# A change to a kernel

A Trainium2 kernel in Tile. Each change is traced through the code before it is run; then its result is given, and at the end why.

## The inputs

From the reference program:

~~~python
D_MODEL = 1024
BATCH = 1
SEQ = 1024
DEPTH = 2
GRID_W = 64
CTX_LEN = 256
HEAD_DIM = 64
ROPE_THETA = 10000.0
Q_BLOCK = 128
MLA_HEADS = 8
MLA_Q_RANK = 256
MLA_KV_RANK = 128
MLA_NOPE = 64
MLA_ROPE = 32
MLA_V = 64
SWA_HEADS = 8
SWA_KV_HEADS = 2
SWA_GROUP = SWA_HEADS // SWA_KV_HEADS
WINDOW = 128
DIFF_HEADS = D_MODEL // (2 * HEAD_DIM)
D_FF = 2816
ALPHA = (2 * DEPTH) ** 0.25
BETA = (8 * DEPTH) ** -0.25
LN_EPS = 1e-5
RMS_EPS = 1e-6
NEG_INF = -1e30
N_EVEN = (DEPTH + 1) // 2
N_ODD = DEPTH // 2
EVEN_Q_SIZES = (MLA_Q_RANK, SWA_HEADS * HEAD_DIM)
EVEN_KV_SIZES = (MLA_KV_RANK, MLA_ROPE, SWA_KV_HEADS * HEAD_DIM, SWA_KV_HEADS * HEAD_DIM)
EVEN_Q_COLS = sum(EVEN_Q_SIZES)
EVEN_IN = EVEN_Q_COLS + sum(EVEN_KV_SIZES)
EVEN_OUT = MLA_HEADS * MLA_V + SWA_HEADS * HEAD_DIM
DIFF_QK_COLS = DIFF_HEADS * 2 * HEAD_DIM
ODD_IN = 3 * DIFF_QK_COLS
ODD_OUT = DIFF_HEADS * 2 * HEAD_DIM
kernel_name = "hybrid_mla_swa_diffattn_dit_block"
~~~

The reference program's inputs, by name, type and shape:

~~~text
x: float32 [1, 1024, 1024]
c: float32 [1, 1024]
ctx: float32 [1, 256, 1024]
c_ctx: float32 [1024]
w_mod: float32 [2, 1024, 6144]
b_mod: float32 [2, 6144]
ln1_g: float32 [2, 1024]
ln1_b: float32 [2, 1024]
ln2_g: float32 [2, 1024]
ln2_b: float32 [2, 1024]
ffn_w_gate: float32 [2, 1024, 2816]
ffn_w_up: float32 [2, 1024, 2816]
ffn_conv_w: float32 [2, 3, 2816]
ffn_conv_b: float32 [2, 2816]
ffn_w_down: float32 [2, 2816, 1024]
ab_w_in: float32 [1, 1024, 1184]
mla_q_norm: float32 [1, 256]
mla_w_qb: float32 [1, 256, 768]
mla_kv_norm: float32 [1, 128]
mla_w_kvb: float32 [1, 128, 1024]
swa_sink: float32 [1, 8]
ab_w_out: float32 [1, 1024, 1024]
diff_w_in: float32 [1, 1024, 3072]
diff_lam_q1: float32 [1, 64]
diff_lam_k1: float32 [1, 64]
diff_lam_q2: float32 [1, 64]
diff_lam_k2: float32 [1, 64]
diff_subln_g: float32 [1, 128]
diff_w_out: float32 [1, 1024, 1024]
~~~

## The kernel

This version passes the check below. Parts that the changes do not touch are left out, as marked.

~~~python
# ... lines 1 to 5 stand in the diff
import concourse.tile as tile
from concourse import mybir
from concourse.bass_utils import run_bass_kernel_spmd
F32 = mybir.dt.float32
F32R = mybir.dt.float32r
AF = mybir.ActivationFunctionType
ALU = mybir.AluOpType
AX = mybir.AxisListType
P = 128
D = 1024
KT = D // P
SEQ = 1024
CTX = 256
TOK = SEQ + CTX
GRID_W = 64
# ... lines 21 to 28 left out
TT = [(0, 512), (512, 512), (1024, 256)]
SWAP16 = [(j + 16) % 32 for j in range(32)]
# ... lines 31 to 40 left out
V_N = V_LAM + 256
class Net:
# ... lines 43 to 49 stand in the diff
    def pool(self, name, bufs=1, side="left", psum=False):
        kw = dict(space=bass.MemoryType.PSUM) if psum else dict(side=side, reuse_waits="tile")
        return self.tc.alloc_tile_pool(name=name, bufs=bufs, **kw)
    def t(self, pool, shape, dtype=F32, tag=None, bufs=None):
        return pool.tile(shape, dtype, name=self.name(tag), tag=tag, **({} if bufs is None else dict(bufs=bufs)))
    def load(self, out, in_):
        self.nc.sync.dma_start(out, in_)
    def fetch(self, out, in_):
        self.nc.gpsimd.dma_start(out, in_)
    def hi(self, out, src):
        self.nc.scalar.activation(out, src, AF.Copy)
    def lo(self, out, src, hi, eng=None):
        (eng or self.nc.gpsimd).tensor_tensor(out, src, hi.bitcast(F32), op=ALU.subtract)
    def mm(self, out, lhsT, rhs, start, stop):
        self.nc.tensor.matmul(out, lhsT, rhs, start=start, stop=stop)
    def gemm3(self, out, pairs):
        n = len(pairs)
        for i, (wh, wl, xh, xl) in enumerate(pairs):
            self.mm(out, wh, xh, i == 0, False)
            self.mm(out, wh, xl, False, False)
            self.mm(out, wl, xh, False, i == n - 1)
    def consts(self):
        nc, ins = self.nc, self.ins
# ... lines 73 to 91 left out
        self.siluc = self.t(p, [P, KT, 32], tag="siluc")
        nc.vector.memset(self.siluc[:, :, :], 0.0)
# ... lines 94 to 100 stand in the diff
                c0 = 2048 * g + 512 * j
# ... lines 102 to 110 stand in the diff
        for c in range(2):
            o = self.modv[l][:, 16 * g : 16 * g + 16, c].rearrange("p (j t) -> p t j", j=4)
            i = pt.rearrange("p t (j r) -> p t j r", j=4)[:, :, :, c]
# ... lines 114 to 119 stand in the diff
        return self.sc1[l][:, 8 * which : 8 * which + 8, c]
    def weight(self, pool, src, n=1024, tag="w", rbufs=3, sbufs=2, rtag="wraw"):
        raw = self.t(pool, [P, n], tag=rtag, bufs=rbufs)
        self.load(raw[:, :], src)
        h = self.t(pool, [P, n], F32R, tag=tag + "h", bufs=sbufs)
        l = self.t(pool, [P, n], F32R, tag=tag + "l", bufs=sbufs)
        self.hi(h[:, :], raw[:, :])
        self.lo(l[:, :], raw[:, :], h[:, :])
        return h, l
# ... lines 129 to 139 stand in the diff
        nc = self.nc
        w = ps.shape[-1]
        h = self.t(tmp, [P, 512], F32R, tag="sph", bufs=2)
        l = self.t(tmp, [P, 512], F32R, tag="spl", bufs=2)
        h, l = h[:rows, :w], l[:rows, :w]
        if table is None:
# ... lines 146 to 155 stand in the diff
                    nc.sync.dma_start(part, y[64 * i : 64 * i + 64, :].bitcast(F32))
            else:
                nc.sync.dma_start(d, y.bitcast(F32))
    def rstd(self, tmp, ms, n, mul, eps):
# ... lines 160 to 165 left out
    def spread(self, tmp, ppool, ptag, r, nb):
# ... lines 167 to 170 left out
        bc = self.t(ppool, [P, 512], tag=ptag)
# ... lines 172 to 174 left out
    def rms(self, tmp, ppool, ptag, src, g, out_h, out_l):
        nc = self.nc
        n = len(src)
        st = self.t(ppool, [P, 512], tag=ptag)
        for t0, w in TT:
            sq = self.t(tmp, [P, 512], tag="sq", bufs=2)
# ... lines 181 to 189 left out
        for t0, w in TT:
            bc = self.spread(tmp, ppool, ptag, r[:, t0 // P : (t0 + w) // P], w // P)
            for i in range(n):
                y = self.t(tmp, [P, 512], tag="rmsy", bufs=2)
                nc.vector.scalar_tensor_tensor(y[:, :w], src[i][:, t0 : t0 + w], g[:, i : i + 1], bc[:, :w],
# ... lines 195 to 200 stand in the diff
            ps = self.t(ppool, [P, 512], tag=ptag)
            for k in range(KT):
                j = k % 4
                nc.tensor.matmul(ps[32 * j : 32 * j + 32, :w], self.ones[:, 0:32], src(k),
# ... lines 205 to 219 left out
        st = self.t(ppool, [P, 512], tag=ptag)
# ... lines 221 to 223 left out
        bc = self.spread(tmp, ppool, ptag, r[:, :nb], nb)
        for k in range(KT):
            nc.vector.tensor_tensor(acc[:, k, :w], acc[:, k, :w], bc[:, :w], op=ALU.mult)
    def affine_parts(self, src, w, a, b, hh, hl, tmp, keep=None):
# ... lines 228 to 235 left out
    def ln_vec(self, l, i, b):
        c = V_LN + 32 * l + 16 * i + 8 * b
        return self.vecs[:, c : c + 8]
# ... lines 239 to 250 left out
    def __init__(self):
        self.at = {}
    def add(self, slot, kind, fn):
        self.at.setdefault(slot, {}).setdefault(kind, []).append(fn)
    def run(self, each=None):
        for slot in sorted(self.at):
            for kind in self.ORDER:
                for fn in self.at[slot].get(kind, ()):
                    fn()
            if each is not None:
                each()
def turn_over(N, ptiles, kts, pool, ppool, ptag, bufs, ptbufs):
    nc = N.nc
    ps = N.t(ppool, [P, 512], tag=ptag, bufs=bufs)
    n = 0
    for kc in kts:
        for pt in ptiles:
            nc.tensor.transpose(ps[:, n * P : (n + 1) * P], pt[:, kc : kc + P], N.ident[:, :])
            n += 1
    h = N.t(pool, [P, 512], F32R, tag="pth", bufs=ptbufs)
    l = N.t(pool, [P, 512], F32R, tag="ptl", bufs=ptbufs)
# ... lines 272 to 286 stand in the diff
        hl = N.t(N.ph, [P, KT, w], F32R, tag=f"hl{t}")
        c = t // 2
        src = N.ins["ctxT"] if c else N.ins["xT"]
        a, b = N.mod1(0, 1, c), N.mod(0, 0, c)
        for k in range(KT):
            x = N.t(N.sa, [P, 512], tag="x", bufs=3)
            N.load(x[:, :w], src[k * P : (k + 1) * P, t0 - 1024 * c : t0 - 1024 * c + w])
            y = N.t(N.sa, [P, 512], tag="affy", bufs=2)
            nc.gpsimd.tensor_scalar(y[:, :w], x[:, :w], a[:, k : k + 1], b[:, k : k + 1], op0=ALU.mult, op1=ALU.add)
            N.hi(hh[:, k, :], y[:, :w])
            N.lo(hl[:, k, :], y[:, :w], hh[:, k, :], eng=nc.vector)
# ... lines 298 to 304 stand in the diff
    return ps[:m, :w]
def even_project(N):
    nc, ins = N.nc, N.ins
    sa = N.sa
    dp = N.dram
    cos = N.t(sa, [P, SEQ], tag="cos")
    sin = N.t(sa, [P, SEQ], tag="sin")
    N.load(cos[:, :], ins["rope64"][0])
    N.load(sin[:, :], ins["rope64"][1])
    N.qs_d = [N.t(dp, [2, 2, 64, TOK], F32, tag=f"qs{i}") for i in range(4)]
    N.ks_d = [N.t(dp, [P, TOK], F32, tag=f"ks{x}") for x in "hl"]
    v32 = N.t(sa, [P, TOK], tag="v32")
# ... lines 317 to 326 stand in the diff
            N.spill(d[0][:, t0 : t0 + w], d[1][:, t0 : t0 + w], ps, sa, tab)
        return post
    def rotated_pair(d):
        def post(t, t0, w, ps):
            tab = (cos[:, t0 : t0 + w], sin[:, t0 : t0 + w], SWAP16) if t < 2 else None
            N.spill(*[tuple(d[i, x, :, t0 : t0 + w] for i in range(2)) for x in range(2)], ps, sa, tab)
        return post
    def plain(dst, m=P):
# ... lines 335 to 347 stand in the diff
        for v in range(2):
# ... lines 349 to 355 stand in the diff
        one(ins["w_in0"][i], 1024, plain(N.qa[i]))
def window_attention(N):
    nc, ins = N.nc, N.ins
    sb = N.pool("scratch_b", side="right")
    qq = N.pool("psum_b", psum=True, bufs=2)
    scale = 64.0 ** -0.5
# ... lines 362 to 368 left out
    ks, qs = [], []
    for v in range(2):
        pair = []
# ... lines 372 to 388 left out
    S = Slots()
    def group(s0, p0, v, q0, t, band):
        wb = P * len(band)
        st = N.t(sb, [P, 3, 4], tag="stat", bufs=4)
        scores, ptiles = {}, {}
# ... lines 394 to 417 left out
        def norm():
            nc.vector.tensor_tensor(st[:, 1, :], st[:, 1, :], st[:, 2, :], op=ALU.add)
            nc.vector.reciprocal(st[:, 2, :], st[:, 1, :])
            for g in range(4):
                p = ptiles[g][:, : 256 + wb]
                nc.gpsimd.tensor_scalar(p, p, st[:, 2, g : g + 1], 1.0, op0=ALU.mult, op1=ALU.mult)
        S.add(s0 + 6, "vector", norm)
        kts = [(0, 8), (P, 9)] + [(256 + i * P, b[1]) for i, b in enumerate(band)]
        parts, acc = {}, []
        def turn(i):
            parts[i] = turn_over(N, [ptiles[g] for g in range(4)], [kts[i][0]], sb, qq, "tp", 2, 3)
        def value(i):
            if i == 0:
                acc.append(N.t(qq, [P, 512], tag="o", bufs=2))
            o, w = acc[0], N.vs[:, kts[i][1], v, :]
            for x in range(2):
                N.mm(o[:, :], w, parts[i][x][:, :], i + x == 0, i == len(kts) - 1 and x == 1)
        def end():
# ... lines 436 to 440 left out
            c0 = q0 - TT[t][0]
# ... lines 442 to 444 left out
        for i in range(len(kts)):
            S.add(p0 + i, "turn", lambda i=i: turn(i))
            S.add(p0 + i + 1, "value", lambda i=i: value(i))
        S.add(p0 + len(kts) + 1, "end", end)
    starts, at = [], 10
    for v, q0, t, band in groups:
        starts.append(at)
# ... lines 452 to 459 stand in the diff
    nc, ins = N.nc, N.ins
    sc = N.pool("scratch_c", side="right")
    qq = N.pool("psum_c", psum=True, bufs=3)
    dp = N.dram
    cos = N.t(sc, [P, SEQ], tag="cos")
    sin = N.t(sc, [P, SEQ], tag="sin")
    N.load(cos[:, :], ins["rope32"][0])
    N.load(sin[:, :], ins["rope32"][1])
    N.qn_d = [N.t(dp, [P, 2, TOK], F32, tag=f"qn{i}") for i in range(6)]
    N.kn_d = [N.t(dp, [P, 2, TOK], F32, tag=f"kn{i}") for i in range(4)]
    N.kr_d = N.t(dp, [32, 2, TOK], F32, tag="kr")
# ... lines 471 to 476 left out
    for t, (t0, w) in enumerate(TT):
        src = N.kr[:32, t0 : t0 + w]
# ... lines 479 to 493 left out
        ps = N.t(qq, [P, 512], tag="acc", bufs=5)
        c = slice(b * P, (b + 1) * P)
        N.gemm3(ps[:, :], [(kvn[0][0][:, c], kvn[1][0][:, c], kvb[0][:, 512:1024], kvb[1][:, 512:1024])])
        src = ps.rearrange("p (h e) -> p h e", h=8)
        hi, lo = N.vm[:, b, :, 0:64], N.vm[:, b, :, 64:128]
        nc.scalar.activation(hi, src, AF.Copy)
        nc.vector.tensor_tensor(lo, src, hi.bitcast(F32), op=ALU.subtract)
    for i in range(4):
        for t, (t0, w) in enumerate(TT):
# ... lines 503 to 507 left out
        for t, (t0, w) in enumerate(TT):
# ... lines 509 to 516 left out
def latent_attention(N):
    nc = N.nc
    sd = N.pool("scratch_d", side="right")
    qq = N.pool("psum_d", psum=True, bufs=2)
    scale = 96.0 ** -0.5
    S = Slots()
    heads = {}
# ... lines 524 to 536 left out
    def group(s0, p0, h, q0, lat):
        t = min(q0 // 512, 2)
        st = N.t(sd, [P, 6, 2], tag="stat", bufs=6)
        cell = {}
        def dots(ps, b, k0, n):
            q, k = heads[h]
            c = slice(q0 + P * b, q0 + P * b + P)
            for i, (x, y) in enumerate(((0, 0), (0, 1), (1, 0))):
                N.mm(ps, q[:, x, c], k[:, y, k0 : k0 + n], i == 0, i == 2)
        def context():
            sx = cell["sx"] = N.t(qq, [P, 2, CTX], tag="sx", bufs=1)
            for b in range(2):
                dots(sx[:, b, :], b, SEQ, CTX)
        def most_context():
            nc.vector.tensor_reduce(st[:, 0, :], cell["sx"][:, :, :], axis=AX.X, op=ALU.max)
# ... lines 552 to 554 left out
        def latent(b, j):
            if j == 0:
                cell[b] = N.t(qq, [P, 1024], tag="s", bufs=2)
            dots(cell[b][:, 512 * j : 512 * j + 512], b, 512 * j, 512)
# ... lines 559 to 573 left out
        def norm(b):
            r = st[:, 4, b : b + 1]
            if lat:
                nc.vector.tensor_tensor(r, r, st[:, 3, b : b + 1], op=ALU.add)
            nc.vector.reciprocal(st[:, 5, b : b + 1], r)
            p = cell["p", b][:, slice(0 if lat else SEQ, TOK)]
            nc.gpsimd.tensor_scalar(p, p, st[:, 5, b : b + 1], 1.0, op0=ALU.mult, op1=ALU.mult)
# ... lines 581 to 592 left out
        parts, acc = {}, []
        def turn(i):
            parts[i] = turn_over(N, [cell["p", 0], cell["p", 1]], [kts[2 * i] * P, kts[2 * i + 1] * P], sd, qq, "tp", 2, 3)
        def value(i):
            if i == 0:
                acc.append(N.t(qq, [P, 512], tag="o", bufs=1))
            for j in range(2):
                w = N.vm[:, kts[2 * i + j], h, :]
                for x in range(2):
                    N.mm(acc[0][:, :256], w, parts[i][x][:, 256 * j : 256 * j + 256], i + j + x == 0,
                         i == n - 1 and j + x == 2)
        def end():
            low = N.t(sd, [64, 256], tag="olow", bufs=2)
            nc.scalar.activation(low[:, :], acc[0][64:128, :256], AF.Copy)
            c0 = q0 - TT[t][0]
            nc.vector.tensor_tensor(N.oT[t][64 * (h % 2) : 64 * (h % 2) + 64, h // 2, c0 : c0 + 256],
                                    acc[0][0:64, :256], low[:, :], op=ALU.add)
# ... lines 610 to 614 left out
    for h in range(8):
        for i in range(4 if h < 7 else 0):
            S.add(at - lag + 4 + i, "pool", lambda h=h, i=i: fetch(h + 1, i))
# ... lines 618 to 630 stand in the diff
    aff = {c: N.ln_affine(se, l, 0, N.mod1(l, 4, c), N.mod(l, 3, c), f"aff{c}") for c in ((0, 1) if l == 0 else (0,))}
    N.h = [None] * 3
# ... lines 633 to 658 stand in the diff
    qq.release()
    se.release()
# ... lines 661 to 667 stand in the diff
    gpad = [N.t(sf, [P, width], tag=f"g{i}", bufs=1) for i in range(1)]
    spad = N.t(sf, [P, width], tag="s", bufs=1)
# ... lines 670 to 672 left out
        nc.vector.memset(spad[:, c : c + 1], 0.0)
    hidh = N.t(sf, [P, TOK], F32R, tag="hidh", bufs=1)
# ... lines 675 to 682 stand in the diff
        hh, hl = N.h[t]
# ... lines 684 to 690 stand in the diff
            for m in range(KT):
                ps = N.t(qq, [P, 512], tag="f")
                N.gemm3(ps[:, :w], [(wd[0][:, m * P : (m + 1) * P], wd[1][:, m * P : (m + 1) * P],
# ... lines 694 to 718 stand in the diff
        for t in tiles:
            w = TT[t][1]
# ... lines 721 to 789 stand in the diff
    nc.vector.tensor_tensor(prod[:, :, :], lv[:, :, 0, :], lv[:, :, 1, :], op=ALU.mult)
    nc.vector.tensor_reduce(lam[:, 0:2], prod[:, :, :], axis=AX.X, op=ALU.add)
    nc.scalar.activation(lam[:, 0:2], lam[:, 0:2], AF.Exp)
    nc.vector.tensor_tensor(lam[:, 2:3], lam[:, 0:1], lam[:, 1:2], op=ALU.subtract)
# ... lines 794 to 882 stand in the diff
    even_inputs(N)
    even_project(N)
    N.qq.release()
    N.sa.release()
    N.ph.release()
    po = N.pool("mixed")
    N.oT = [N.t(po, [P, KT, w], tag=f"oT{t}") for t, (_, w) in enumerate(TT)]
    window_attention(N)
    N.pvs.release()
    pv = N.pool("mla_values")
    N.vm = N.t(pv, [P, TOK // P, 8, P], F32R, tag="vm")
    latent_prepare(N)
# ... lines 895 to 917 stand in the diff
    rows = SEQ // GRID_W
    row = np.repeat(np.arange(rows), GRID_W).astype(np.float32)
    col = np.tile(np.arange(GRID_W), rows).astype(np.float32)
# ... lines 921 to 923 left out
    cos = np.concatenate([np.cos(ar), np.cos(ar), np.cos(ac), np.cos(ac)], -1)
    sin = np.concatenate([-np.sin(ar), np.sin(ar), -np.sin(ac), np.sin(ac)], -1)
# ... lines 926 to 975 left out
        "w_out0": mtiles(ab_w_out[0]),
# ... lines 977 to 979 left out
        "w_in1": mtiles(w1[:, :2048]),
        "w_v1": A(wv),
        "w_out1": mtiles(diff_w_out[0]),
# ... lines 983 to 986 left out
    ins = {k: nc.dram_tensor(k, v.shape, mybir.dt.from_np(v.dtype), kind="ExternalInput").ap() for k, v in arrays.items()}
    outs = {"yT": nc.dram_tensor("yT", (D, SEQ), F32, kind="ExternalOutput").ap()}
# ... lines 989 to 992 left out
~~~

## The check

Each version is built for the chip and then run in the instruction-level simulator with its race detector on. The run must end, and the outputs must be finite and agree with the reference within bounds. A version can fail by a data race, a semaphore race, a deadlock, NaN or inf, wrong values, a read of memory that it has not written, or a refusal by the build. The simulator fills memory that was never written with NaN and refuses most reads of bytes that still belong to an earlier tile. Tile gives a tile its slot at its first write; tiles of one tag take their slots in the order in which the code first writes them, while other ready work may be reordered; a deadlock over slots is found when the kernel is built.

## Change 1, to the kernel above

~~~diff
--- before.py
+++ after.py
@@ -1,5 +1,5 @@
+import itertools
 import math
-from contextlib import contextmanager
 import numpy as np
 import concourse.bacc as bacc
 import concourse.bass as bass
@@ -43,7 +43,7 @@
     def __init__(self, tc, ins, outs):
         self.tc, self.nc, self.ins, self.outs = tc, tc.nc, ins, outs
         self.uid = 0
-        self.dma_turn = 0
+        self.tb = 2
     def name(self, s):
         self.uid += 1
         return f"{s}_{self.uid}"
@@ -94,7 +94,8 @@
         nc.scalar.activation(self.siluc[:, :, 0:2], self.cvec[:, :, :], AF.Silu)
     def mod_group(self, l, g, wpool, ppool, ptag, bufs):
         nc = self.nc
-        ps = self.t(ppool, [P, 512], tag=ptag)
+        one = dict(bufs=1) if ptag == "mod" else {}
+        ps = self.t(ppool, [P, 512], tag=ptag, **one)
         for k in range(KT):
             for j in range(4):
                 w = self.t(wpool, [P, 512], tag="wm", bufs=bufs)
@@ -102,9 +103,11 @@
                 self.load(w[:, :], self.ins["w_mod"][l, k * P : (k + 1) * P, c0 : c0 + 512])
                 nc.tensor.matmul(ps[32 * j : 32 * j + 32, :], self.siluc[:, k, :], w[:, :],
                                  start=k == 0, stop=k == KT - 1, tile_position=(0, 32 * j))
+            if k < KT - 1:
+                yield
         rows = self.t(wpool, [P, 512], tag="row", bufs=1)
         nc.scalar.activation(rows[:, :], ps[:, :], AF.Copy)
-        pt = self.t(ppool, [P, 4, P], tag=ptag)
+        pt = self.t(ppool, [P, 4, P], tag=ptag, **one)
         for t in range(4):
             nc.tensor.transpose(pt[:, t, :], rows[:, t * P : (t + 1) * P], self.ident[:, :])
         b = self.vecs[:, V_BMOD + 48 * l + 16 * g : V_BMOD + 48 * l + 16 * g + 16]
@@ -114,6 +117,7 @@
             nc.vector.tensor_tensor(o, i, b.rearrange("p (j t) -> p t j", j=4), op=ALU.add)
         nc.vector.tensor_scalar(self.sc1[l][:, 16 * g : 16 * g + 16, :], self.modv[l][:, 16 * g : 16 * g + 16, :],
                                 1.0, None, op0=ALU.add)
+        yield
     def mod(self, l, which, c):
         return self.modv[l][:, 8 * which : 8 * which + 8, c]
     def mod1(self, l, which, c):
@@ -129,11 +133,9 @@
     def rope(self, out, ps, cos, sin, swap, tmp, rows=P):
         nc = self.nc
         w = ps.shape[-1]
-        x = self.t(tmp, [P, 512], tag="ropex", bufs=2)
-        r = self.t(tmp, [P, 512], tag="roper", bufs=2)
-        nc.scalar.activation(x[:rows, :w], ps, AF.Copy)
+        r = self.t(tmp, [P, 512], tag="roper", bufs=self.tb)
+        nc.vector.stream_shuffle(r[:rows, :w], ps, swap)
         nc.vector.tensor_tensor(out, ps, cos, op=ALU.mult)
-        nc.vector.stream_shuffle(r[:rows, :w], x[:rows, :w], swap)
         nc.gpsimd.tensor_tensor(r[:rows, :w], r[:rows, :w], sin, op=ALU.mult)
         nc.gpsimd.tensor_tensor(out, out, r[:rows, :w], op=ALU.add)
     def spill(self, dh, dl, ps, tmp, table=None, rows=P):
@@ -146,10 +148,10 @@
             nc.scalar.activation(h, ps, AF.Copy)
             nc.vector.tensor_tensor(l, ps, h.bitcast(F32), op=ALU.subtract)
         else:
-            y = self.t(tmp, [P, 512], tag="spy", bufs=2)
+            y = self.t(tmp, [P, 512], tag="spy", bufs=self.tb)
             self.rope(y[:rows, :w], ps, *table, tmp, rows)
             self.hi(h, y[:rows, :w])
-            self.lo(l, y[:rows, :w], h, eng=nc.vector)
+            self.lo(l, y[:rows, :w], h)
         for d, y in ((dh, h), (dl, l)):
             if isinstance(d, tuple):
                 for i, part in enumerate(d):
@@ -195,6 +197,9 @@
                                                op0=ALU.mult, op1=ALU.mult)
                 self.hi(out_h[i][:, t0 : t0 + w], y[:, :w])
                 self.lo(out_l[i][:, t0 : t0 + w], y[:, :w], out_h[i][:, t0 : t0 + w])
+    def parts(self, t):
+        pool = self.pctx if t == 2 else self.pbig
+        return [self.t(pool, [P, KT, TT[t][1]], F32R, tag=f"b{t}{x}") for x in "hl"]
     def norm(self, acc, w, tmp, ppool, ptag):
         nc = self.nc
         def total(src):
@@ -272,15 +277,14 @@
     nc.scalar.activation(h[:, : n * P], ps[:, : n * P], AF.Copy)
     nc.vector.tensor_tensor(l[:, : n * P], ps[:, : n * P], h[:, : n * P].bitcast(F32), op=ALU.subtract)
     return h, l
-def in_order(N):
-    e = mybir.EngineType
-    import contextlib; return contextlib.nullcontext()
 def even_inputs(N):
     nc = N.nc
     N.ph = N.pool("h0")
     N.sa = N.pool("scratch_a", side="right")
-    N.qq = N.pool("psum_a", psum=True, bufs=3)
-    N.mod_group(0, 0, N.sa, N.qq, "gen", 8)
+    N.qq = N.pool("psum_a", psum=True, bufs=1)
+    N.acc_tag = ("acc", 7)
+    for _ in N.mod_group(0, 0, N.sa, N.qq, "mod", 8):
+        pass
     N.h = []
     for t, (t0, w) in enumerate(TT):
         hh = N.t(N.ph, [P, KT, w], F32R, tag=f"hh{t}")
@@ -298,7 +302,7 @@
         N.h.append((hh, hl))
 def project(N, wh, wl, t, m=P):
     w = TT[t][1]
-    ps = N.t(N.qq, [P, 512], tag="acc", bufs=5)
+    ps = N.t(N.qq, [P, 512], tag=N.acc_tag[0], bufs=N.acc_tag[1])
     hh, hl = N.h[t]
     N.gemm3(ps[:m, :w], [(wh[:, k * m : (k + 1) * m], wl[:, k * m : (k + 1) * m], hh[:, k, :], hl[:, k, :])
                          for k in range(KT)])
@@ -317,10 +321,12 @@
     N.kva = N.t(N.pj, [P, TOK], tag="kva")
     N.kr = N.t(N.pj, [P, TOK], tag="kr")
     N.qa = [N.t(N.pj, [P, TOK], tag=f"qa{i}") for i in range(2)]
+    mods = itertools.chain(N.mod_group(0, 1, sa, N.qq, "mod", 8), N.mod_group(0, 2, sa, N.qq, "mod", 8))
     def one(src, n, post, m=P):
         wh, wl = N.weight(sa, src, n=n)
         for t, (t0, w) in enumerate(TT):
             post(t, t0, w, project(N, wh, wl, t, m))
+            next(mods, None)
     def rotated(d):
         def post(t, t0, w, ps):
             tab = (cos[:, t0 : t0 + w], sin[:, t0 : t0 + w], SWAP16) if t < 2 else None
@@ -335,13 +341,12 @@
         return lambda t, t0, w, ps: nc.scalar.activation(dst[:m, t0 : t0 + w], ps, AF.Copy)
     one(ins["w_in0"][7], 1024, rotated(N.ks_d))
     one(ins["w_in0"][8], 1024, plain(v32))
-    N.mod_group(0, 1, sa, N.qq, "gen", 8)
     for i in range(4):
         one(ins["w_in0"][2 + i], 1024, rotated_pair(N.qs_d[i]))
     N.vs = N.t(N.pvs, [P, TOK // P, 2, P], F32R, tag="vs")
     for b0 in range(0, TOK // P, 4):
         n = min(4, TOK // P - b0)
-        ps = N.t(N.qq, [P, 512], tag="gen")
+        ps = N.t(N.qq, [P, 512], tag="acc", bufs=7)
         for i in range(n):
             nc.tensor.transpose(ps[:, i * P : (i + 1) * P], v32[:, (b0 + i) * P : (b0 + i + 1) * P], N.ident[:, :])
         src = ps[:, : n * P].rearrange("p (n v e) -> p n v e", n=n, v=2)
@@ -349,7 +354,6 @@
             hi, lo = N.vs[:, b0 : b0 + n, v, 0:64], N.vs[:, b0 : b0 + n, v, 64:128]
             nc.scalar.activation(hi, src[:, :, v, :], AF.Copy)
             nc.vector.tensor_tensor(lo, src[:, :, v, :], hi.bitcast(F32), op=ALU.subtract)
-    N.mod_group(0, 2, sa, N.qq, "gen", 8)
     one(ins["w_in0"][6], 1024, plain(N.kva))
     one(ins["w_kr"], KT * 32, plain(N.kr, 32), 32)
     for i in range(2):
@@ -452,8 +456,7 @@
         at += max(4, 2 + len(band))
     for i, gr in enumerate(groups):
         group(starts[i] - 10, starts[i], *gr)
-    with in_order(N):
-        S.run()
+    S.run()
     qq.release()
     sb.release()
 def latent_prepare(N):
@@ -618,13 +621,12 @@
         for grp in range(5):
             group(at - lag - (0 if grp < 4 else 3), at, h, 256 * grp, grp < 4)
             at += 5 if grp < 4 else 1
-    with in_order(N):
-        for i in range(4):
-            fetch(0, i)
-        S.run()
+    for i in range(4):
+        fetch(0, i)
+    S.run()
     qq.release()
     sd.release()
-def mixer_out(N, l, wname, tiles, dest):
+def mixer_out(N, l, tiles):
     nc, ins = N.nc, N.ins
     se = N.pool("scratch_e")
     qq = N.pool("psum_e", psum=True, bufs=4)
@@ -633,26 +635,30 @@
     for t in tiles:
         t0, w = TT[t]
         c = t // 2
+        src = N.x1_d if l else N.ins["ctxT"] if c else N.ins["xT"]
+        N.load(N.acc[t][:, :, :], src[:, t0 - 1024 * c : t0 - 1024 * c + w].rearrange("(k p) n -> p k n", p=P))
         if l == 0:
-            src = N.ins["ctxT"] if c else N.ins["xT"]
-            N.load(N.acc[t][:, :, :], src[:, t0 - 1024 * c : t0 - 1024 * c + w].rearrange("(k p) n -> p k n", p=P))
             for k in range(KT):
                 nc.scalar.activation(N.acc[t][:, k, :], N.acc[t][:, k, :], AF.Copy, scale=ALPHA)
-        slot = {0: 1, 1: 1, 2: 2}[t]
-        sh, sl = [N.t(N.pbig, [P, KT, TT[slot][1]], F32R, tag=f"b{slot}{x}") for x in "hl"]
+        sh, sl = N.parts({0: 1, 1: 1, 2: 2}[t])
         for k in range(KT):
-            N.hi(sh[:, k, :w], N.oT[t][:, k, :])
-            N.lo(sl[:, k, :w], N.oT[t][:, k, :], sh[:, k, :w])
+            if l == 0:
+                o = N.oT[t][:, k, :]
+            else:
+                o = N.t(se, [P, 512], tag="o", bufs=4)
+                N.load(o[:, :], N.o1_d[k * P : (k + 1) * P, t0 : t0 + w])
+            N.hi(sh[:, k, :w], o)
+            N.lo(sl[:, k, :w], o, sh[:, k, :w])
         gate = N.mod(l, 2, c)
         for m in range(KT):
-            wh, wl = N.weight(se, ins[wname][m], sbufs=2, rbufs=2)
+            wh, wl = N.weight(se, ins[f"w_out{l}"][m], sbufs=2, rbufs=2)
             ps = N.t(qq, [P, 512], tag="acc", bufs=4)
             N.gemm3(ps[:, :w], [(wh[:, k * P : (k + 1) * P], wl[:, k * P : (k + 1) * P], sh[:, k, :w], sl[:, k, :w])
                                 for k in range(KT)])
             nc.vector.scalar_tensor_tensor(N.acc[t][:, m, :], ps[:, :w], gate[:, m : m + 1], N.acc[t][:, m, :],
                                            op0=ALU.mult, op1=ALU.add)
         N.norm(N.acc[t], w, se, qq, "gen")
-        hh, hl = [N.t(N.pbig, [P, KT, w], F32R, tag=f"b{t}{x}") for x in "hl"]
+        hh, hl = N.parts(t)
         v = aff[c]
         N.affine_parts(lambda k: N.acc[t][:, k, :w], w, v[:, 0, :], v[:, 1, :], hh, hl, se, keep=(v[:, 2, :], v[:, 3, :]))
         N.h[t] = (hh, hl)
@@ -661,7 +667,7 @@
 def conv_ffn(N, l, tiles):
     nc, ins = N.nc, N.ins
     sf = N.pool("scratch_f")
-    qq = N.pool("psum_f", psum=True, bufs=8)
+    qq = N.pool("psum_f", psum=True, bufs=7 if l == 0 else 8)
     lat_only = l == 1
     width = 1026 if lat_only else 1284
     base = [1, 513, 1027]
@@ -675,8 +681,6 @@
     hidl = N.t(sf, [P, TOK], F32R, tag="hidl", bufs=1)
     cw = lambda i, f: N.vecs[:, V_CW + 66 * l + 22 * i + f : V_CW + 66 * l + 22 * i + f + 1]
     cb = lambda f: N.vecs[:, V_CB + 22 * l + f : V_CB + 22 * l + f + 1]
-    if l == 0:
-        aff = {c: N.ln_affine(sf, 0, 1, N.mod1(1, 1, c), N.mod(1, 0, c), f"aff{c}") for c in (0, 1)} if False else None
     def gemm(wt, t):
         w = TT[t][1]
         ps = N.t(qq, [P, 512], tag="f")
@@ -684,7 +688,27 @@
         N.gemm3(ps[:, :w], [(wt[0][:, k * P : (k + 1) * P], wt[1][:, k * P : (k + 1) * P], hh[:, k, :w], hl[:, k, :w])
                             for k in range(KT)])
         return ps[:, :w]
-    def down(f, wd):
+    def finish(t):
+        w = TT[t][1]
+        c = t // 2
+        N.norm(N.acc[t], w, sf, qq, "f")
+        if l == 0:
+            v = N.aff1[c]
+            hh, hl = N.parts(t)
+            N.affine_parts(lambda k: N.acc[t][:, k, :w], w, v[:, 0, :], v[:, 1, :], hh, hl, sf,
+                           keep=(v[:, 2, :], v[:, 3, :]) if c == 0 else None)
+            if c == 0:
+                t0 = TT[t][0]
+                nc.sync.dma_start(N.x1_d[:, t0 : t0 + w].rearrange("(k p) n -> p k n", p=P), N.acc[t][:, :, :])
+            N.h[t] = (hh, hl)
+        else:
+            for k in range(KT):
+                y = N.t(sf, [P, 512], tag="affy", bufs=2)
+                nc.scalar.activation(y[:, :w], N.acc[t][:, k, :w], AF.Identity,
+                                     scale=N.ln_vec(1, 1, 0)[:, k : k + 1], bias=N.ln_vec(1, 1, 1)[:, k : k + 1])
+                nc.sync.dma_start(N.outs["yT"][k * P : (k + 1) * P, TT[t][0] : TT[t][0] + w], y[:, :w])
+    mods = itertools.chain(*(N.mod_group(1, g, sf, qq, "mod", 4) for g in range(3))) if l == 0 else iter(())
+    def downs(f, wd):
         for t in tiles:
             t0, w = TT[t]
             gate = N.mod(l, 5, t // 2)
@@ -694,25 +718,11 @@
                                      hidh[:, t0 : t0 + w], hidl[:, t0 : t0 + w])])
                 nc.vector.scalar_tensor_tensor(N.acc[t][:, m, :w], ps[:, :w], gate[:, m : m + 1], N.acc[t][:, m, :w],
                                                op0=ALU.mult, op1=ALU.add)
+                yield
             if f == NF - 1:
                 finish(t)
-    def finish(t):
-        w = TT[t][1]
-        c = t // 2
-        N.norm(N.acc[t], w, sf, qq, "f")
-        if l == 0:
-            v = N.aff1[c]
-            hh, hl = [N.t(N.pbig, [P, KT, w], F32R, tag=f"b{t}{x}") for x in "hl"]
-            N.affine_parts(lambda k: N.acc[t][:, k, :w], w, v[:, 0, :], v[:, 1, :], hh, hl, sf,
-                           keep=(v[:, 2, :], v[:, 3, :]) if c == 0 else None)
-            N.h[t] = (hh, hl)
-        else:
-            for k in range(KT):
-                y = N.t(sf, [P, 512], tag="affy", bufs=2)
-                nc.scalar.activation(y[:, :w], N.acc[t][:, k, :w], AF.Identity,
-                                     scale=N.ln_vec(1, 1, 0)[:, k : k + 1], bias=N.ln_vec(1, 1, 1)[:, k : k + 1])
-                nc.sync.dma_start(N.outs["yT"][k * P : (k + 1) * P, TT[t][0] : TT[t][0] + w], y[:, :w])
-    pending = None
+    share = -(-8 * len(tiles) // (len(tiles) + 1))
+    down = iter(())
     for f in range(NF):
         wg = N.weight(sf, ins["w_gate"][l, f], tag="wf", sbufs=3)
         g = gpad[0]
@@ -721,69 +731,122 @@
             ps = gemm(wg, t)
             nc.scalar.activation(g[:, base[t] : base[t] + w], ps, AF.Copy)
             nc.scalar.activation(spad[:, base[t] : base[t] + w], ps, AF.Identity, scale=cw(1, f), bias=cb(f))
+            for _ in itertools.islice(down, share):
+                pass
         n = width - 2
         for sh, i in ((0, 0), (2, 2)):
             nc.vector.scalar_tensor_tensor(spad[:, 1 : 1 + n], g[:, sh : sh + n], cw(i, f), spad[:, 1 : 1 + n],
                                            op0=ALU.mult, op1=ALU.add)
         nc.scalar.activation(spad[:, 1 : 1 + n], spad[:, 1 : 1 + n], AF.Silu)
-        if pending:
-            down(*pending)
         wu = N.weight(sf, ins["w_up"][l, f], tag="wf", sbufs=3)
         for t in tiles:
             t0, w = TT[t]
             ps = gemm(wu, t)
             s = spad[:, base[t] : base[t] + w]
             nc.vector.tensor_tensor(s, s, ps, op=ALU.mult)
+            for _ in down:
+                pass
             N.hi(hidh[:, t0 : t0 + w], s)
             N.lo(hidl[:, t0 : t0 + w], s, hidh[:, t0 : t0 + w])
-        if l == 0 and f in (1, 3, 5):
-            N.mod_group(1, f // 2, sf, qq, "f", 4)
-        pending = (f, N.weight(sf, ins["w_down"][l, f * P : (f + 1) * P, :], tag="wd", sbufs=1))
+            next(mods, None)
+        down = downs(f, N.weight(sf, ins["w_down"][l, f * P : (f + 1) * P, :], tag="wd", sbufs=1))
+    for _ in mods:
+        pass
     if l == 0:
         N.aff1 = {c: N.ln_affine(sf, 0, 1, N.mod1(1, 1, c), N.mod(1, 0, c), f"aff{c}") for c in (0, 1)}
-    down(*pending)
+    for _ in down:
+        pass
     qq.release()
     sf.release()
-def odd_project(N):
-    nc, ins = N.nc, N.ins
+def odd_scratch(N):
+    dp = N.dram
+    N.q1 = [N.t(dp, [2, 64, 2, SEQ], F32, tag=f"q1{i}") for i in range(8)]
+    N.k1 = [N.t(dp, [2, 2, 64, TOK], F32, tag=f"k1{i}") for i in range(8)]
+    N.v1 = [N.t(dp, [P, 2, TOK // P, P], F32, tag=f"v1{i}") for i in range(8)]
+    N.o1_d = N.t(dp, [D, SEQ], F32, tag="o1")
+class OddProject:
+    def __init__(self, N, pool, ppool, tag, bufs, wbufs):
+        self.N, self.pool, self.ppool = N, pool, ppool
+        self.tag, self.bufs, self.wbufs = tag, bufs, wbufs
+    def tables(self):
+        N = self.N
+        self.cos = N.t(self.pool, [P, SEQ], tag="cos", bufs=1)
+        self.sin = N.t(self.pool, [P, SEQ], tag="sin", bufs=1)
+        N.load(self.cos[:, :], N.ins["rope64"][0])
+        N.load(self.sin[:, :], N.ins["rope64"][1])
+    def table(self, t):
+        if t == 2:
+            return None
+        t0, w = TT[t]
+        return self.cos[:, t0 : t0 + w], self.sin[:, t0 : t0 + w], SWAP16
+    def product(self, ps, pairs):
+        n = len(pairs)
+        for i, (wh, wl, xh, xl) in enumerate(pairs):
+            self.N.mm(ps, wh, xh, i == 0, False)
+            yield
+            self.N.mm(ps, wh, xl, False, False)
+            yield
+            self.N.mm(ps, wl, xh, False, i == n - 1)
+            yield
+    def features(self, src, tiles, out):
+        N = self.N
+        wh, wl = N.weight(self.pool, src, sbufs=self.wbufs, rbufs=2)
+        for t in tiles:
+            w = TT[t][1]
+            hh, hl = N.h[t]
+            ps = N.t(self.ppool, [P, 512], tag=self.tag, bufs=self.bufs)
+            yield from self.product(ps[:, :w], [(wh[:, k * P : (k + 1) * P], wl[:, k * P : (k + 1) * P], hh[:, k, :], hl[:, k, :])
+                                                for k in range(KT)])
+            N.spill(*out(t), ps[:, :w], self.pool, self.table(t))
+    def query(self, h):
+        def out(t):
+            c = slice(TT[t][0], TT[t][0] + TT[t][1])
+            return [self.N.q1[h].rearrange("m r x t -> (m r) x t")[:, x, c] for x in range(2)]
+        return self.features(self.N.ins["w_in1"][h], (0, 1), out)
+    def key(self, h, tiles):
+        def out(t):
+            c = slice(TT[t][0], TT[t][0] + TT[t][1])
+            return [tuple(self.N.k1[h][m, x, :, c] for m in range(2)) for x in range(2)]
+        return self.features(self.N.ins["w_in1"][8 + h], tiles, out)
+    def value(self, i, tiles):
+        N = self.N
+        ws = [N.weight(self.pool, N.ins["w_v1"][i, j], sbufs=self.wbufs, rbufs=2) for j in range(2)]
+        for t in tiles:
+            hh, hl = N.h[t]
+            for b in range(TT[t][1] // P):
+                c = slice(b * P, (b + 1) * P)
+                ps = N.t(self.ppool, [P, 512], tag=self.tag, bufs=self.bufs)
+                yield from self.product(ps[:, :256], [
+                    (hh[:, k, c], hl[:, k, c], ws[k // 4][0][:, (k % 4) * 256 : (k % 4) * 256 + 256],
+                     ws[k // 4][1][:, (k % 4) * 256 : (k % 4) * 256 + 256]) for k in range(KT)])
+                blk = TT[t][0] // P + b
+                h = N.t(self.pool, [P, 512], F32R, tag="sph", bufs=2)
+                l = N.t(self.pool, [P, 512], F32R, tag="spl", bufs=2)
+                N.nc.scalar.activation(h[:, :256], ps[:, :256], AF.Copy)
+                N.nc.vector.tensor_tensor(l[:, :256], ps[:, :256], h[:, :256].bitcast(F32), op=ALU.subtract)
+                for e in range(2):
+                    for x, y in enumerate((h, l)):
+                        N.nc.sync.dma_start(N.v1[2 * i + e][:, x, blk, :], y[:, e * P : (e + 1) * P].bitcast(F32))
+def odd_context(N):
     sg = N.pool("scratch_g")
-    N.qq = N.pool("psum_g", psum=True, bufs=3)
-    dp = N.dram
-    cos = N.t(sg, [P, SEQ], tag="cos", bufs=1)
-    sin = N.t(sg, [P, SEQ], tag="sin", bufs=1)
-    N.load(cos[:, :], ins["rope64"][0])
-    N.load(sin[:, :], ins["rope64"][1])
-    N.q1 = [[N.t(dp, [P, SEQ], F32, tag=f"q1{i}{x}") for x in "hl"] for i in range(8)]
-    N.k1 = [[N.t(dp, [P, TOK], F32, tag=f"k1{i}{x}") for x in "hl"] for i in range(8)]
-    N.v1 = [[N.t(dp, [P, TOK // P, 256], F32, tag=f"v1{i}{x}") for x in "hl"] for i in range(4)]
-    def qk(i, d, tiles):
-        wh, wl = N.weight(sg, ins["w_in1"][i], sbufs=4)
-        for t in tiles:
-            t0, w = TT[t]
-            tab = (cos[:, t0 : t0 + w], sin[:, t0 : t0 + w], SWAP16) if t < 2 else None
-            N.spill(d[0][:, t0 : t0 + w], d[1][:, t0 : t0 + w], project(N, wh, wl, t), sg, tab)
-    def values(i):
-        ws = [N.weight(sg, ins["w_v1"][i, j], sbufs=4) for j in range(2)]
-        for b in list(range(0, 4)) + [8, 9] + list(range(4, 8)):
-            t = b // 4
-            c = slice((b % 4) * P, (b % 4) * P + P)
-            hh, hl = N.h[t]
-            ps = N.t(N.qq, [P, 512], tag="acc", bufs=5)
-            N.gemm3(ps[:, :256], [(hh[:, k, c], hl[:, k, c], ws[k // 4][0][:, (k % 4) * 256 : (k % 4) * 256 + 256],
-                                   ws[k // 4][1][:, (k % 4) * 256 : (k % 4) * 256 + 256]) for k in range(KT)])
-            N.spill(N.v1[i][0][:, b, :], N.v1[i][1][:, b, :], ps[:, :256], sg)
+    qq = N.pool("psum_g", psum=True)
+    pr = OddProject(N, sg, qq, "acc", 8, 3)
     for i in range(8):
-        qk(8 + i, N.k1[i], (0, 2, 1))
-        if i % 2 == 0:
-            values(i // 2)
-        qk(i, N.q1[i], (0, 1))
-    N.qq.release()
+        for _ in pr.key(i, (2,)):
+            pass
+    for i in range(4):
+        for _ in pr.value(i, (2,)):
+            pass
+    qq.release()
     sg.release()
 def odd_attention(N):
     nc = N.nc
     sh = N.pool("scratch_h")
-    qq = N.pool("psum_h", psum=True, bufs=3)
+    qq = N.pool("psum_h", psum=True, bufs=1)
+    N.tb = 1
     scale = 64.0 ** -0.5
+    pr = OddProject(N, sh, qq, "proj", 1, 2)
+    pr.tables()
     prod = N.t(sh, [P, 2, 64], tag="lamp", bufs=1)
     lam = N.t(sh, [P, 4], tag="lam", bufs=1)
     lv = N.vecs[:, V_LAM : V_LAM + 256].rearrange("p (a b e) -> p a b e", a=2, b=2)
@@ -794,89 +857,139 @@
     nc.vector.tensor_scalar(lam[:, 3:4], lam[:, 2:3], LAMBDA_INIT, -1.0, op0=ALU.add, op1=ALU.mult)
     gsub = N.t(sh, [P, 1], tag="gsub", bufs=1)
     nc.vector.tensor_scalar(gsub[:, :], N.vecs[:, V_SUB : V_SUB + 1], 1.0 - LAMBDA_INIT, None, op0=ALU.mult)
-    for h in range(8):
-        qh, kk = [], []
+    S = Slots()
+    heads = {}
+    def fetch_keys(h):
+        ks = []
         for m in range(2):
-            rows = slice(64 * m, 64 * m + 64)
-            pair = []
+            k = N.t(sh, [P, TOK], F32R, tag="k", bufs=3)
+            N.fetch(k[:, :], N.k1[h][m].rearrange("x r t -> (x r) t"))
+            ks.append(k)
+        heads["k", h] = ks
+    def fetch_values(h):
+        v = heads["v", h] = N.t(sh, [P, 2, TOK // P, P], F32R, tag="v", bufs=2)
+        N.fetch(v[:, :, :, :], N.v1[h][:, :, :, :])
+    def fetch_queries(h, half):
+        qs = []
+        for m in range(2):
+            q = N.t(sh, [P, 2, 512], F32R, tag="q", bufs=4)
+            for e in range(2):
+                N.fetch(q[64 * e : 64 * e + 64, :, :], N.q1[h][m][:, :, 512 * half : 512 * half + 512])
+            qs.append(q)
+        heads["q", h, half] = qs
+    def group(s0, p0, h, grp):
+        st = N.t(sh, [P, 8, 2, 2], tag="stat", bufs=4)
+        cell = {}
+        def dots(ps, b, m, k0, n):
+            c = 256 * (grp % 2) + P * b
             for x in range(2):
-                q = N.t(sh, [P, SEQ], F32R, tag=f"q{x}", bufs=3)
-                for half in range(2):
-                    N.fetch(q[64 * half : 64 * half + 64, :], N.q1[h][x][rows, :])
-                pair.append(q)
-            k = N.t(sh, [P, TOK], F32R, tag="k", bufs=3)
-            for x in range(2):
-                N.fetch(k[64 * x : 64 * x + 64, :], N.k1[h][x][rows, :])
-            qh.append(pair)
-            kk.append(k)
-        vv = []
-        for x in range(2):
-            v = N.t(sh, [P, TOK // P, P], F32R, tag=f"v{x}", bufs=2)
-            N.fetch(v[:, :, :], N.v1[h // 2][x][:, :, P * (h % 2) : P * (h % 2) + P])
-            vv.append(v)
-        for grp in range(4):
-            ptiles = []
-            st = N.t(sh, [P, 2, 16], tag="stat", bufs=4)
-            for b in range(2):
-                q0 = 256 * grp + P * b
-                c = slice(q0, q0 + P)
-                sx = N.t(qq, [P, 2, CTX], tag="sx", bufs=1)
-                ss, ps = [], []
-                for m in range(2):
-                    s = N.t(qq, [P, 1024], tag="s", bufs=2)
-                    for j in range(2):
-                        for x in range(2):
-                            N.mm(s[:, 512 * j : 512 * j + 512], qh[m][x][:, c], kk[m][:, 512 * j : 512 * j + 512], x == 0, x == 1)
-                    for x in range(2):
-                        N.mm(sx[:, m, :], qh[m][x][:, c], kk[m][:, SEQ:TOK], x == 0, x == 1)
-                    ss.append(s)
-                nc.vector.tensor_reduce(st[:, b, 0:2], sx[:, :, :], axis=AX.X, op=ALU.max)
-                for m in range(2):
-                    p = N.t(sh, [P, TOK], tag=f"p{m}", bufs=4 if m == 0 else 2)
-                    nc.vector.tensor_reduce(st[:, b, 2 + m : 3 + m], ss[m][:, :], axis=AX.X, op=ALU.max)
-                    nc.vector.tensor_scalar(st[:, b, 4 + m : 5 + m], st[:, b, 2 + m : 3 + m], st[:, b, m : m + 1], -scale,
-                                            op0=ALU.max, op1=ALU.mult)
-                    nc.scalar.activation(p[:, SEQ:TOK], sx[:, m, :], AF.Exp, bias=st[:, b, 4 + m : 5 + m], scale=scale,
-                                         accum_out=st[:, b, 6 + m : 7 + m])
-                    nc.scalar.activation(p[:, :SEQ], ss[m][:, :], AF.Exp, bias=st[:, b, 4 + m : 5 + m], scale=scale,
-                                         accum_out=st[:, b, 8 + m : 9 + m])
-                    ps.append(p)
-                nc.vector.tensor_tensor(st[:, b, 6:8], st[:, b, 6:8], st[:, b, 8:10], op=ALU.add)
-                nc.vector.reciprocal(st[:, b, 10:11], st[:, b, 7:8])
-                nc.vector.scalar_tensor_tensor(st[:, b, 11:12], st[:, b, 10:11], lam[:, 3:4], st[:, b, 6:7],
-                                               op0=ALU.mult, op1=ALU.mult)
-                nc.gpsimd.tensor_scalar(ps[1][:, :], ps[1][:, :], st[:, b, 11:12], 1.0, op0=ALU.mult, op1=ALU.mult)
-                nc.gpsimd.tensor_tensor(ps[0][:, :], ps[0][:, :], ps[1][:, :], op=ALU.add)
-                ptiles.append(ps[0])
-            o = N.t(qq, [P, 512], tag="gen", bufs=3)
-            for i in range(0, 10, 2):
-                ph, pl = turn_over(N, ptiles, [i * P, (i + 1) * P], sh, qq, "gen", 3, 3)
-                for j in range(2):
-                    r = slice(256 * j, 256 * j + 256)
-                    kt = i + j
-                    N.mm(o[:, :256], vv[0][:, kt, :], ph[:, r], kt == 0, False)
-                    N.mm(o[:, :256], vv[1][:, kt, :], ph[:, r], False, False)
-                    N.mm(o[:, :256], vv[0][:, kt, :], pl[:, r], False, kt == 9)
-            sq = N.t(sh, [P, 256], tag="osq", bufs=2)
-            og = N.t(sh, [P, 256], tag="og", bufs=2)
-            nc.scalar.activation(sq[:, :], o[:, :256], AF.Square)
-            nc.scalar.activation(og[:, :], o[:, :256], AF.Identity, scale=gsub[:, :])
-            ms = N.t(qq, [P, 512], tag="gen", bufs=3)
+                N.mm(ps, heads["q", h, grp // 2][m][:, x, c : c + P], heads["k", h][m][:, k0 : k0 + n], x == 0, x == 1)
+        def context(b):
+            sx = cell["sx", b] = N.t(qq, [P, 2, CTX], tag="sx")
+            for m in range(2):
+                dots(sx[:, m, :], b, m, SEQ, CTX)
+        def keep(b):
+            sx = cell["sx", b]
+            nc.vector.tensor_reduce(st[:, 0, b, :], sx[:, :, :], axis=AX.X, op=ALU.max)
+            y = cell["y", b] = N.t(sh, [P, 2, CTX], tag="sxc", bufs=1)
+            nc.scalar.activation(y[:, :, :], sx[:, :, :], AF.Copy)
+        def latent(b, m):
+            s = cell["s", b, m] = N.t(qq, [P, 1024], tag="s", bufs=2)
+            for j in range(2):
+                dots(s[:, 512 * j : 512 * j + 512], b, m, 512 * j, 512)
+        def soft(b, m):
+            s, y = cell["s", b, m], cell["y", b]
+            mx = st[:, 2, b, m : m + 1]
+            nc.vector.tensor_reduce(st[:, 1, b, m : m + 1], s[:, :], axis=AX.X, op=ALU.max)
+            nc.vector.tensor_tensor(mx, st[:, 1, b, m : m + 1], st[:, 0, b, m : m + 1], op=ALU.max)
+            nc.vector.tensor_scalar(mx, mx, -scale, None, op0=ALU.mult)
+            p = cell["p", b, m] = N.t(sh, [P, TOK], tag=f"p{m}", bufs=4 if m == 0 else 1)
+            nc.scalar.activation(p[:, :SEQ], s[:, :], AF.Exp, bias=mx, scale=scale, accum_out=st[:, 3, b, m : m + 1])
+            nc.scalar.activation(p[:, SEQ:TOK], y[:, m, :], AF.Exp, bias=mx, scale=scale, accum_out=st[:, 4, b, m : m + 1])
+        def join(b):
+            nc.vector.tensor_tensor(st[:, 5, b, :], st[:, 3, b, :], st[:, 4, b, :], op=ALU.add)
+            s0, s1, f = st[:, 5, b, 0:1], st[:, 5, b, 1:2], st[:, 6, b, 0:1]
+            nc.vector.reciprocal(st[:, 6, b, 1:2], s1)
+            nc.vector.scalar_tensor_tensor(f, st[:, 6, b, 1:2], lam[:, 3:4], s0, op0=ALU.mult, op1=ALU.mult)
+            p0, p1 = cell["p", b, 0], cell["p", b, 1]
+            nc.vector.scalar_tensor_tensor(p0[:, :], p1[:, :], f, p0[:, :], op0=ALU.mult, op1=ALU.add)
+        for b in range(2):
+            S.add(s0 + 2 * b, "score", lambda b=b: context(b))
+            S.add(s0 + 1 + 2 * b, "vector", lambda b=b: keep(b))
+            for m in range(2):
+                S.add(s0 + 2 * b + m, "score", lambda b=b, m=m: latent(b, m))
+                S.add(s0 + 2 * b + m + 1, "vector", lambda b=b, m=m: soft(b, m))
+            S.add(s0 + 3 + 2 * b, "vector", lambda b=b: join(b))
+        parts, acc = {}, []
+        def turn(i):
+            parts[i] = turn_over(N, [cell["p", 0, 0], cell["p", 1, 0]], [2 * i * P, (2 * i + 1) * P], sh, qq, "tp", 1, 2)
+        def value(i):
+            if i == 0:
+                acc.append(N.t(qq, [P, 512], tag="o"))
+            v = heads["v", h]
+            for j in range(2):
+                kt = 2 * i + j
+                ph, pl = [y[:, 256 * j : 256 * j + 256] for y in parts[i]]
+                N.mm(acc[0][:, :256], v[:, 0, kt, :], ph, kt == 0, False)
+                N.mm(acc[0][:, :256], v[:, 1, kt, :], ph, False, False)
+                N.mm(acc[0][:, :256], v[:, 0, kt, :], pl, False, kt == 9)
+        def end():
+            o = acc[0][:, :256]
+            sq = N.t(sh, [P, 256], tag="osq", bufs=1)
+            og = N.t(sh, [P, 256], tag="og", bufs=1)
+            nc.scalar.activation(sq[:, :], o, AF.Square)
+            nc.scalar.activation(og[:, :], o, AF.Identity, scale=gsub[:, :])
+            ms = N.t(qq, [P, 512], tag="tp", bufs=1)
             for b in range(2):
                 nc.tensor.matmul(ms[:, b : b + 1], sq[:, b * P : (b + 1) * P], N.ones[:, 0:1], start=True, stop=True)
             r = N.t(sh, [P, 8], tag="rst", bufs=2)
-            nc.vector.tensor_tensor(r[:, 0:2], st[:, :, 6], st[:, :, 6], op=ALU.mult)
+            s0 = st[:, 5, :, 0]
+            nc.vector.tensor_tensor(r[:, 0:2], s0, s0, op=ALU.mult)
             nc.vector.tensor_scalar(r[:, 0:2], r[:, 0:2], RMS_EPS, None, op0=ALU.mult)
             nc.vector.scalar_tensor_tensor(r[:, 2:4], ms[:, 0:2], 1.0 / P, r[:, 0:2], op0=ALU.mult, op1=ALU.add)
             nc.gpsimd.tensor_tensor(r[:, 4:6], r[:, 2:4], N.neghalf[:, 0:2], op=ALU.pow)
-            bc = N.spread(sh, qq, "gen", r[:, 4:6], 2)
-            t, c0 = grp // 2, 256 * (grp % 2)
-            nc.vector.tensor_tensor(N.oT[t][:, h, c0 : c0 + 256], og[:, :], bc[:, :256], op=ALU.mult)
+            bc = N.spread(sh, qq, "tp", r[:, 4:6], 2)
+            nc.vector.tensor_tensor(og[:, :], og[:, :], bc[:, :256], op=ALU.mult)
+            nc.sync.dma_start(N.o1_d[h * P : (h + 1) * P, 256 * grp : 256 * grp + 256], og[:, :])
+        for i in range(5):
+            S.add(p0 + i, "turn", lambda i=i: turn(i))
+            S.add(p0 + i + 1, "value", lambda i=i: value(i))
+        S.add(p0 + 6, "end", end)
+    LAG = 7
+    for h in range(8):
+        s = LAG + 20 * h
+        for grp in range(4):
+            group(s + 5 * grp - LAG, s + 5 * grp, h, grp)
+        if h:
+            S.add(s - LAG - 4, "pool", lambda h=h: fetch_keys(h))
+            S.add(s - LAG - 3, "pool", lambda h=h: fetch_queries(h, 0))
+            S.add(s - LAG + 2, "pool", lambda h=h: fetch_values(h))
+        S.add(s - LAG + 6, "pool", lambda h=h: fetch_queries(h, 1))
+    lat = (0, 1)
+    for x in (pr.key(0, lat), pr.query(0), pr.value(0, lat), pr.key(1, lat), pr.query(1)):
+        for _ in x:
+            pass
+    fetch_keys(0)
+    fetch_queries(0, 0)
+    fetch_values(0)
+    rest = []
+    for h in range(2, 8):
+        rest += [pr.key(h, lat), pr.query(h)]
+        if h % 2 == 0:
+            rest.append(pr.value(h // 2, lat))
+    rest = itertools.chain(*rest)
+    def each():
+        for _ in itertools.islice(rest, 9):
+            pass
+    S.run(each)
+    for _ in rest:
+        pass
     qq.release()
     sh.release()
 def body(tc, ins, outs):
     N = Net(tc, ins, outs)
     N.dram = tc.alloc_tile_pool(name="dram", bufs=1, space=bass.MemoryType.DRAM)
+    N.x1_d = N.t(N.dram, [D, SEQ], F32, tag="x1")
     N.consts()
     N.pj = N.pool("latents", side="right")
     N.pvs = N.pool("swa_values", side="right")
@@ -895,23 +1008,24 @@
     N.pj.release()
     latent_attention(N)
     pv.release()
+    N.pbig = N.pool("parts", side="right")
+    N.pctx = N.pool("context", side="right")
     pacc = N.pool("residual", side="right")
     N.acc = [N.t(pacc, [P, KT, w], tag=f"acc{t}") for t, (_, w) in enumerate(TT)]
-    N.pbig = N.pool("parts", side="right")
-    mixer_out(N, 0, "w_out0", (0, 2, 1), None)
+    mixer_out(N, 0, (0, 2, 1))
     po.release()
-    conv_ffn(N, 0, (0, 2, 1))
-    odd_project(N)
+    conv_ffn(N, 0, (2, 0, 1))
+    pacc.release()
+    odd_scratch(N)
+    odd_context(N)
+    N.pctx.release()
+    odd_attention(N)
+    pacc = N.pool("residual1", side="right")
+    N.acc = [N.t(pacc, [P, KT, 512], tag=f"acc{t}") for t in range(2)]
+    mixer_out(N, 1, (0, 1))
+    conv_ffn(N, 1, (0, 1))
+    pacc.release()
     N.pbig.release()
-    po = N.pool("mixed1")
-    N.oT = [N.t(po, [P, KT, 512], tag=f"oT{t}") for t in range(2)]
-    odd_attention(N)
-    N.pbig = N.pool("parts1", side="right")
-    mixer_out(N, 1, "w_out1", (0, 1), None)
-    po.release()
-    conv_ffn(N, 1, (0, 1))
-    N.pbig.release()
-    pacc.release()
     N.pc.release()
     N.dram.release()
 def rope_table(dim):
~~~

### Trace

1. Inventory, in diff order.
- Imports: `itertools` in, `contextmanager` out. `dma_turn` becomes `tb = 2`.
- `mod_group` becomes a generator, with PSUM tag "mod" at one buffer.
- `rope` shuffles straight from `ps` and drops "ropex". `spill` moves `lo` to GpSimd.
- New `parts(t)`: t=2 in `pctx`, the rest in `pbig`. `in_order` goes.
- psum_a holds "mod" 1 + "acc" 7. Modulation is spread over `one`.
- `mixer_out` reads `x1_d`/`o1_d` for l=1. `conv_ffn` turns `down` into a generator and writes `x1_d`.
- `odd_project` is split into `odd_context` and work inside `odd_attention`, which is rewritten on `Slots`. `body` reorders pools.

2. Do all modulation steps of layer 0 run? Each group yields 7 times at k<7 and once at the end, so 8; two groups make 16. `one` runs for ks, v32, four qs, kva, kr and two qa: 10 calls × 3 tiles = 30 `next` calls. The 16th resumption executes the whole tail before its yield. Group 0 is drained in `even_inputs`. Every modv[0] column exists before `mixer_out`.

3. PSUM for "mod": `ps` stays open over yields, while `pt` is first written after `rows` has copied `ps`. One slot serves. Banks: 1 + 7 = 8 in psum_a, 1 + 7 = 8 in psum_f. The four matmuls at column tiles 0/32/64/96 share a bank in different quadrants, and each clears only its own quadrant with `start=k == 0`. The skill page "PSUM — Partial Sum Buffer" makes such groups independent.

4. `rope`: VectorE reads fp32 `ps` from PSUM and writes SBUF `r`. GpSimd then touches only `r`, `sin` and `out`, all SBUF. `lo` in the table branch reads `y` and `h`, both SBUF. The branch without a table keeps VectorE for `ps`. No GpSimd operand is in PSUM.

5. `conv_ffn`, l=0, tiles (2,0,1): share = ceil(24/4) = 6. At f=0 `down` is empty. At f=1 the gate loop runs 3×6 = 18 of the 24 steps of downs(0), and the first up tile drains the rest at `for _ in down:` before `N.hi(hidh...)`. So hidh/hidl are not overwritten before their reads. "wd" has one slot, and wd(f) is written after that drain. l=1: share 6, 12 of 16, same drain. f=21: its down runs after the loop, after `for _ in mods` and after `N.aff1`. Mods need 24 steps, 22 come from the loop, the drain gives the rest. `finish` therefore finds aff1.

6. `parts`: in `mixer_out`, t=0 puts sh/sl in b1 and hh in b0; t=2 uses b2 twice, t=1 uses b1 twice, the earlier reader always before the later writer. `finish` reallocates b0, b1, b2 after the last gemm of f=21. Does l=1 lose ALPHA? Layer 0 writes acc to `x1_d` after `affine_parts` with the same `keep` as before; the old code carried that acc unscaled into layer 1. Columns 0–511 and 512–1023 are both written.

7. Layouts. q1 is [m, r, x, t]; `(m r)` merges cleanly to 128 rows, and the fetch takes [64, 2, 512] into each partition half. k1 is [m, x, r, t]; `(x r)` puts high rows at 0–63 and low rows at 64–127. So q_x against k gives q_x·(kh+kl), summed over x. v1[2i+e][:, x, blk] receives columns e*128 on, which head h=2i+e reads. c reaches at most 256+128+128 = 512.

8. Could a fetch be traced before its producer? The slots run contiguously from 0 to 168, and `each` advances 9 yields after a slot. key or query: 48 yields, with the last spill needing one more. value: 192. Ends: key2 48, query2 96, value1 288, key3 336, query3 384, key4 432, query4 480, value2 672, key5 720, query5 768, key6 816, query6 864, value3 1056, key7 1104, query7 1152.
Keys of h are fetched at slot 20h-4, after 9(20h-4) yields: h=2 324, h=4 684, h=6 1044, h=7 1224. Values at 20h+2: h=2 378 > 288, h=4 738 > 672, h=6 1098 > 1056. Heads 0 and 1 are produced before the run. All producers precede their fetches.

9. Slot lives in `odd_attention`, with group start s0.
- sx: context(0)@0, keep(0)@1, context(1)@2, keep(1)@3, next group @5. One slot is enough.
- s: four latents at 0..3, each read by `soft` one slot later. Two suffice.
- sxc: keep(0)@1, last read @2, keep(1)@3. p1: written @2, joined @3, next written @4.
- p0: four slots, and the fifth tile is first written @11, where turn(4) of the first group also reads. Turn(4) depends on nothing of the fifth tile, so even the adverse order leaves it ready.
- o: end@p0+6 meets the next value(0)@p0+6. `ORDER` is left out. `end` needs only old "o", "tp", osq, og, "rst" and the scratch of `spread`, so no cycle forms either way.
- k: three slots; the second tile of head h waits for reads up to slot 20h-2, none of which needs it.
- stat: three alive, four slots. q: four, v: two, both enough.
Banks: proj 1, sx 1, s 4, tp 1, o 1 = 8.

10. Arithmetic: f = lam3·s0/s1, p0 + f·p1 = s0·(p0/s0 − λp1/s1). The eps term is RMS_EPS·s0², so the factor cancels. The combine has two SBUF inputs, both from partition 0.

11. SBUF in `odd_attention`, bytes: cos/sin 8192, wraw 8192, wh/wl 16384, sph/spl 8192, spy/roper 4096, k 15360, v 20480, q 16384, stat 512, sxc 2048, p0 20480, p1 5120, pth/ptl 8192, osq/og 2048, small 640: 136320. With `pbig` 65536 the sum is 201856, against about 208 KiB. That leaves about 11,000 for constants and for the scratch of `spread`. Both are left out; a few KiB each seems likely. Not fully closable. Pool release follows stack order: pacc, pctx, later residual1, pbig.

12. In `mixer_out`, l=1 passes the bare tile `o` to `hi` and `lo`, not `o[:, :]`. Tiles do accept `.rearrange` in the passing code, but no printed line passes one bare as an operand. Some risk of a build refusal remains. Also unseen: whether `ORDER` holds "score", and whether hidden lines use `contextmanager`.

13. Weighing: no printed line gives a certain fault. The riskiest new accesses are the DRAM fetches of q1/k1/v1 against the trickled projection, closed by `itertools.islice(rest, 9)` with the counts of step 8. What remains is a refusal over space or over the bare `o`. The forecast is a pass.

Verdict before the run: it passes the check (chance of passing: 77 in 100).

### Result

The version passed the check.

## Why change 1 passed

A near version was refused by the build:

~~~text
ValueError: Not enough space for pool "scratch_h" with 139.125 kb per partition, max_allocated=0 in MemoryType.SB. There was 136.84375 kb per partition left
  Pool allocated at kernel.py:52
  line 1103, in kernel: body(tc, ins, outs)
  line 1028, in body: N.pc.release()
~~~

From that version to this one:

~~~diff
--- before.py
+++ after.py
@@ -44,5 +44,5 @@
         self.tc, self.nc, self.ins, self.outs = tc, tc.nc, ins, outs
         self.uid = 0
-        self.dma_turn = 0
+        self.tb = 2
     def name(self, s):
         self.uid += 1
@@ -134,5 +134,5 @@
         nc = self.nc
         w = ps.shape[-1]
-        r = self.t(tmp, [P, 512], tag="roper", bufs=2)
+        r = self.t(tmp, [P, 512], tag="roper", bufs=self.tb)
         nc.vector.stream_shuffle(r[:rows, :w], ps, swap)
         nc.vector.tensor_tensor(out, ps, cos, op=ALU.mult)
@@ -149,5 +149,5 @@
             nc.vector.tensor_tensor(l, ps, h.bitcast(F32), op=ALU.subtract)
         else:
-            y = self.t(tmp, [P, 512], tag="spy", bufs=2)
+            y = self.t(tmp, [P, 512], tag="spy", bufs=self.tb)
             self.rope(y[:rows, :w], ps, *table, tmp, rows)
             self.hi(h, y[:rows, :w])
@@ -844,4 +844,5 @@
     sh = N.pool("scratch_h")
     qq = N.pool("psum_h", psum=True, bufs=1)
+    N.tb = 1
     scale = 64.0 ** -0.5
     pr = OddProject(N, sh, qq, "proj", 1, 2)
~~~

The place that decided the fit is SBUF in `odd_attention`. In the near version "scratch_h" asked for 139.125 KiB per partition and 136.84375 KiB was left, so it was 2.28125 KiB over and the build stopped.

The lines that differ are the buffer counts of "roper" and "spy". Each is a `[P, 512]` fp32 tile, 2048 bytes per partition. `N.tb = 1`, set before the pool's first tile, takes one buffer off each tag, 4096 bytes together. The request falls to 135.125 KiB and fits with 1.71875 KiB (1760 bytes) to spare. The passing run confirms that it fits.

Earlier pools keep `self.tb = 2`, so only the full pool loses the double buffer. One buffer each is still sound. Both tiles are created and last read within one `spill` call, with `r` read by the final add into `out` and `y` by `self.hi` and `self.lo`. The next call only waits.

The rule, that a tag costs its buffer count times its largest tile and the pool must fit in what live pools leave, comes from the message and the tile allocation in the code.

The other real risk, a fetch traced before its producer, is closed by the order of `rest` and `itertools.islice(rest, 9)`.

On a chip. No chip run of this version is shown, and a pass in the simulator leaves that open.

The trace in hindsight. Step 11 decided it. Its 136320 bytes recount correctly with "spy/roper 4096", which is the one-buffer size, though `N.tb = 1` is never named. The message implies 138368 bytes; the missing 2048 are likely the scratch of `spread`, left out.

Two steps are false in detail. Step 5, "22 come from the loop": `next(mods, None)` stands inside `for t in tiles`, so there are 22 × 3 = 66 calls, and the 24 steps end at f=7. Step 9, "reads up to slot 20h-2": the second key tile replaces m=0 of the previous head, last read at slot 20h-3. Neither changes the outcome.

The pass settles the doubts of steps 11 and 12: space, `ORDER`, `contextmanager` and the bare `o`. Step 9 on `ORDER` and step 11 on constants rested on left-out lines.

To carry over. When projection work moves into a pool that already holds attention tiles, add up every tag times its buffers, helper scratch included, against what live pools leave; here one buffer on two tags decided the fit.
